# A change to a kernel

A Trainium2 kernel in Tile. Each change is traced through the code before it is run; then its result is given, and at the end why.

## The inputs

From the reference program:

~~~python
D_MODEL = 1024
BATCH = 1
SEQ = 512
DEPTH = 1
DEC_BATCH = 8
DEC_SEQ = 1
PAST_LEN = 2048
PAGE_SIZE = 128
HEAD_DIM = 64
ROPE_DIM = HEAD_DIM // 4
ROPE_THETA = 500000.0
DSWA_GROUPS = ((128, 1), (512, 4), (2048, 16))
HEADS_PER_GROUP = 4
N_GROUPS = len(DSWA_GROUPS)
A_HEADS = N_GROUPS * HEADS_PER_GROUP
A_QKV = A_HEADS * HEAD_DIM
A_OUT = HEADS_PER_GROUP * HEAD_DIM
BAND = 128
M_HEADS = 4
M_INNER = D_MODEL
M_DK = M_INNER // M_HEADS
M_DV = M_INNER // M_HEADS
CONV_W = 4
M_CHUNK = 64
D_FF = -(-(8 * D_MODEL) // (3 * 256)) * 256
PLE_DIM = 256
EPS = 1e-6
NEG = -1e30
OFF_AQ = 0
OFF_AK = OFF_AQ + A_QKV
OFF_AV = OFF_AK + A_QKV
OFF_MQ = OFF_AV + A_QKV
OFF_MK = OFF_MQ + M_INNER
OFF_MV = OFF_MK + M_INNER
OFF_MO = OFF_MV + M_INNER
OFF_MI = OFF_MO + M_INNER
OFF_MF = OFF_MI + M_HEADS
OFF_GA = OFF_MF + M_HEADS
OFF_GB = OFF_GA + D_MODEL
IN_COLS = OFF_GB + D_MODEL
kernel_name = 'dilated_swa_mlstm_hybrid_step'
~~~

The reference program's inputs, by name, type and shape:

~~~text
x_prompt: float32 [1, 512, 1024]
x_sample: float32 [8, 1, 1024]
cache_kv_w128: float32 [1, 8, 128, 2, 4, 64]
cache_kv_w512: float32 [1, 8, 512, 2, 4, 64]
cache_kv_w2048: float32 [1, 8, 2048, 2, 4, 64]
state_conv: float32 [1, 8, 3, 2048]
state_C: float32 [1, 8, 4, 256, 256]
state_n: float32 [1, 8, 4, 256]
state_m: float32 [1, 8, 4]
p_prompt: float32 [1, 1, 512, 256]
p_sample: float32 [1, 8, 1, 256]
norm_mix: float32 [1, 1024]
w_in: float32 [1, 1024, 8456]
conv_w: float32 [1, 4, 2048]
conv_b: float32 [1, 2048]
b_igate: float32 [1, 4]
b_fgate: float32 [1, 4]
mh_norm: float32 [1, 4, 256]
w_proj_a: float32 [1, 256, 1024]
w_proj_b: float32 [1, 1024, 1024]
w_out: float32 [1, 1024, 1024]
norm_ffn: float32 [1, 1024]
w_gate: float32 [1, 1024, 2816]
w_up: float32 [1, 1024, 2816]
w_down: float32 [1, 2816, 1024]
norm_ple: float32 [1, 1024]
w_ple_gate: float32 [1, 1024, 1024]
w_ple_proj: float32 [1, 256, 1024]
norm_final: float32 [1024]
~~~

## The kernel

This version passes the check below. Parts that the changes do not touch are left out, as marked.

~~~python
import bisect
from contextlib import ExitStack
from itertools import cycle
import numpy as np
import concourse.bass as bass
from concourse import mybir
F32 = mybir.dt.float32
F32R = mybir.dt.float32r
AF = mybir.ActivationFunctionType
ALU = mybir.AluOpType
AX = mybir.AxisListType
PSUM = bass.MemoryType.PSUM
DRAM = bass.MemoryType.DRAM
TP, TS = 512, 8
# ... lines 15 to 18 left out
NFF = 22
# ... lines 20 to 29 left out
        sb = ctx.enter_context(tc.tile_pool(name="sb", bufs=1))
# ... lines 31 to 34 left out
PAR = {
    "A": dict(LIM=1.8, SLACK=1.5, THIN=0.8, BIAS=0.3, EVLIM=2.0, PLIM=0.3),
    "B": dict(LIM=0.8, SLACK=0.51, THIN=0.8, BIAS=0.24, EVLIM=1.97, PLIM=0.01),
    "C": dict(LIM=1.59, SLACK=0.52, THIN=0.8, BIAS=0.02, EVLIM=2.16, PLIM=0.5),
    "D": dict(LIM=1.28, SLACK=1.14, THIN=0.8, BIAS=0.32, EVLIM=1.71, PLIM=0.38),
}
class Clock:
    LAT = dict(pe=0.25, act=0.17, dve=0.15, pool=0.15)
    WINDOW = 3.413
    def __init__(self):
        self.t = dict(pe=0.0, act=0.0, dve=0.0, pool=0.0, sp=0.0, hw=0.0, dma=0.0)
        self.slot, self.count, self.wr, self.rd = {}, {}, {}, {}
        self.thin, self.table = 0.0, None
        self.held = []
        self.end, self.busy, self.slow = self.WINDOW, 0.0, 1.0
    def keys(self, ap):
        n = ap.tensor.name
        k = self.slot.get(n, n)
        if k[0] != "pp":
# ... lines 54 to 61 left out
        self.slot[tile.tensor.name] = (tag, i % bufs)
        return tile
    def cost(self, eng, op, out, aps, args):
# ... lines 65 to 86 left out
        per = dict(tensor_tensor=0.00235, tensor_scalar=0.0037,
# ... lines 88 to 106 left out
    def last(self, d, k, eng):
        return max((t for e, t in d.get(k, {}).items() if e != eng), default=0.0)
    def start(self, eng, outs, ins):
        s = self.t[eng]
        for x in ins:
            for k in self.keys(x):
                s = max(s, self.last(self.wr, k, eng))
        for x in outs:
            for k in self.keys(x):
                s = max(s, self.last(self.wr, k, eng), self.last(self.rd, k, eng))
# ... lines 117 to 132 left out
    def emit(self, eng, op, args, kw):
        aps = [x for x in list(args) + list(kw.values()) if hasattr(x, "tensor")]
        outs = [aps[0]]
        if "accum_out" in kw:
            outs.append(kw["accum_out"])
        if op == "tensor_tensor_reduce":
            outs.append(args[-1])
# ... lines 140 to 155 left out
    def ready(self, x):
        return max(self.last(self.wr, k, None) for k in self.keys(x))
    def idle(self, tag, i, bufs):
        k = (tag, i % bufs)
        return max(self.last(self.wr, k, None), self.last(self.rd, k, None))
class Engine:
    def __init__(self, ck, name, e):
        self.ck, self.name, self.e = ck, name, e
    def __getattr__(self, op):
        fn = getattr(self.e, op)
        def call(*args, **kw):
            fn(*args, **kw)
            self.ck.emit(self.name, op, args, kw)
        return call
def _body(nc, a, const, sb, psp, drp):
# ... lines 171 to 179 stand in the diff
        w = WIDTH.get(tag, 520)
        if tag in used:
            used[tag] += 1
        return ck.new(sb.tile(list(shape or (128, w)), dt, name=name, tag=tag, bufs=NB[tag]), tag, NB[tag])
    def small(n, name):
        return tl("sm" if n <= 4 else "sm48", name, (128, n))
    def pair():
        used["pp"] += 1
        return ck.new(psp.tile([128, 2, 512], F32, name="pp", tag="pp", bufs=2), "pp", 2)
    def bank(shape=(128, 512)):
        used["b1"] += 1
        return ck.new(psp.tile(list(shape), F32, name="b1", tag="b1", bufs=4), "b1", 4)
    def f(x):
        return x.bitcast(F32)
    def p2(x):
        return x.rearrange("p (a b) -> p a b", a=2)
    def free(n, tag):
        used[tag] -= n
    P = dict(PAR["A"])
    def on(engs, *tiles, lim=None, **rooms):
        engs = engs.split()
        def ok():
            for tag, n in rooms.items():
                if tag in used and used[tag] + n > NB[tag]:
                    return False
            now = ck.t["pe"]
            for tag, n in rooms.items():
                i = ck.count.get(tag, 0)
                if any(ck.idle(tag, i + j, NB[tag]) > now + P["SLACK"] for j in range(n)):
                    return False
            if engs[0] == "pe":
                t = now
            else:
                t = min(ck.t[e] for e in engs)
                if t > now + (P["LIM"] if lim is None else lim):
                    return False
                t = max(t, now) + 0.1
            return all(ck.ready(x) <= t for x in tiles)
        return ok
    class Cycle:
        def __init__(self, tags):
            self.tags, self.i = tags, 0
        def next(self, n):
            return [self.tags[(self.i + k) % len(self.tags)] for k in range(n)]
# ... lines 224 to 226 left out
    class Procs:
        def __init__(self):
            self.evs, self.live = [], []
        def spawn(self, gen, first=False):
            (self.evs if first else self.live).append([None, gen])
        def run(self):
            for q in (self.evs, self.live):
                for p in list(q):
                    while p[0] is None or p[0]():
                        try:
                            p[0] = next(p[1])
# ... lines 238 to 240 left out
    pr = Procs()
    idle = [0]
    def stall():
        t = ck.t["pe"]
        feed()
        pr.run()
# ... lines 247 to 253 left out
    def store(dst, src, then=None):
# ... lines 255 to 259 left out
        pr.spawn(g())
    def pick(names, op, out, ins):
        def end(n):
            aps = [out] + ins
            s, cost = ck.start(n, [out], ins), ck.cost(n, op, out, aps, ())
            if ck.shares(n, op, aps):
                s, _ = ck.port(s, cost)
            return s + cost + (P["BIAS"] if n == "dve" else 0.0)
        return min(names, key=end)
    ENG = dict(act=S_, dve=V, pool=G_)
# ... lines 270 to 279 left out
        V.scalar_tensor_tensor(dst, x, sc, y, op0=op0, op1=op1)
# ... lines 281 to 292 left out
    def split(hi, lo, src, scale=None):
        if scale is None:
# ... lines 295 to 297 left out
        if pick(("act", "dve"), "tensor_scalar", hi, [src]) == "act":
            S_.activation(hi, src, AF.Copy, scale=scale)
        else:
            V.tensor_scalar(hi, src, scale, None, op0=ALU.mult)
        stt(lo, src, scale, f(hi), ALU.mult, ALU.subtract)
    def hl(src, tag, name, scale=None, w=520):
        hi = tl(tag, name + "h", (128, w), F32R)
        lo = tl(tag, name + "l", (128, w), F32R)
        split(hi, lo, src, scale)
        return hi, lo
    jobs, order = [], []
    order_pos = [0]
    copies = []
    for g, w in enumerate(WINS):
        for b in range(8):
            for r0 in range(0, w - 1, 256):
                copies.append((g, b, r0, min(w - 1, r0 + 256)))
    copies.reverse()
    def cache_copy():
        if copies:
            g, b, r0, r1 = copies.pop()
            SP.dma_start(a[f"kvout{g}"][b, r0:r1], a[f"cache{g}"][b, r0 + 1:r1 + 1])
    def job(chunks, rhs, evac, M=128, group=None, half=None, keep=None):
        j = dict(chunks=chunks, rhs=rhs, evac=evac, M=M, keep=keep, halves=(0, 1) if half is None else (half,), nk=sum(c[2] for c in chunks), i=0)
        jobs.append(j)
        if group is None:
            order.extend((j, c) for c in range(len(chunks)))
        return j
    def group(js):
        n = max(len(j["chunks"]) for j in js)
        for c in range(n):
            order.extend((j, c) for j in js if c < len(j["chunks"]))
    PRODS = {1: ("11", "B11"), 2: ("12", "B21"), 3: ("S4", "B22"), 4: ("22", "T4"), 5: ("S1", "T1"),
             6: ("S2", "T2"), 7: ("S3", "T3")}
    WLAST = {"11": 5, "12": 4, "21": 5, "22": 6}
    def wino(src, rhs, evac, nk=4, early=False):
        j = dict(src=src, rhs=rhs, evac=evac, nk=nk, raw={}, ps={}, tags=wraws[0], p5=not early,
                 seq=(1, 5, 2, 6, 3, 7, 4) if early else (1, 2, 6, 5, 3, 7, 4))
        j["load"] = {0: ("11",), 1: ("21", "22"), 2: ("12",)} if early else {0: ("11",), 1: ("12",), 2: ("21", "22")}
        order.extend((j, c) for c in range(7))
    def product(j, n, engs="dve", *tiles, **kw):
        return lambda: n in j["ps"] and on(engs, j["ps"][n], *tiles, lim=P["EVLIM"], **kw)()
    def pieces(t0, t1, tags, out, lim=None, there=None):
        (b11, b12), (b21, b22) = ([t[:, s] for s in HS] for t in (t0, t1))
        p = {}
        out.append(p)
        def part(x, *names):
            yield on("act dve", x, lim=lim)
            w = [tl(next(tags), "piece", (128, 520), F32R) for _ in names]
            if len(w) == 1:
                w = [w[0][:, s] for s in HS]
            split(*w, x)
            for n, s in zip(names, HS):
                p[n] = tuple(w) if len(names) == 1 else (w[0][:, s], w[1][:, s])
        yield on("dve pool", t0, lim=lim, z=2)
        ta, tb = tl("z", "ta", (128, 520)), tl("z", "tb", (128, 520))
        (s1, s3), (s2, s4) = ([t[:, s] for s in HS] for t in (ta, tb))
        sub(s1, b12, b11)
        yield from part(b11, "B11")
        if there:
            yield from part(s1, "T1")
            yield there
        yield on("dve pool", t1, lim=lim)
        sub(s3, b22, b12)
        yield from part(t1, "B21", "B22")
        yield on("dve pool", ta, lim=lim)
        add(s2, s3, b11)
        yield on("dve pool", tb, lim=lim)
        sub(s4, b21, s2)
        if there:
            yield from part(tb, "T2", "T4")
            yield from part(s3, "T3")
        else:
            yield from part(ta, "T1", "T3")
            yield from part(tb, "T2", "T4")
        free(2, "z")
# ... lines 374 to 378 left out
            V.tensor_tensor(out, x, j["ps"][n], op=ALU.add)
# ... lines 380 to 401 left out
    def onto(j, a, b, half=False):
        a0, a1 = (a[:, s] for s in HS)
        b0 = b[:, HS[0]]
        left = [2]
        def into(x, y):
            yield on("dve pool", x, y)
            add(x, x, y)
            left[0] -= 1
            if not left[0]:
                free(1, "y")
        def sum_up():
            yield product(j, 1, "dve", a)
            if half:
                stt(a0, j["ps"][1], 0.5, a0, ALU.mult, ALU.add)
            else:
                V.tensor_tensor(a0, a0, j["ps"][1], op=ALU.add)
        yield product(j, 1, "act dve", y=1)
        uv = tl("y", "uv")
        u, v = (uv[:, s] for s in HS)
        if half:
            S_.activation(u, j["ps"][1], AF.Copy, scale=0.5)
        else:
            copy(u, j["ps"][1])
        yield from sum_up()
        free(1, "b1")
        yield from plus(j, 2, a0, a0, half)
        yield from plus(j, 6, u, u, half)
        yield from plus(j, 5, v, u, half)
        pr.spawn(into(a1, v))
        pr.spawn(into(b, uv))
        yield from plus(j, 3, a1, a1, half)
        yield from plus2(j, 7, b, half)
        yield from plus(j, 4, b0, b0, half)
        yield lambda: not left[0]
# ... lines 436 to 438 left out
    def dma_chunk():
# ... lines 440 to 449 left out
        src, _, n = j["chunks"][ci]
# ... lines 451 to 454 left out
        raw = tl("raw", "raw", (128, 4, 128))
# ... lines 456 to 498 left out
    def split_chunk():
        c = split_at[0]
        j, ci = order[c]
        if "src" in j:
            split_at[0] += 1
            raw = j["raw"][PRODS[j["seq"][ci]][0]]
# ... lines 505 to 514 left out
        raw = raws.pop(c)[:, :n, :M]
        hi = tl(next(keeptags) if key else "hi", "whi", (128, 4, 128), F32R)
        lo = tl(next(keeptags) if key else "lo", "wlo", (128, 4, 128), F32R)
# ... lines 518 to 521 left out
    def feed(force=False):
        while split_at[0] < min(len(order), order_pos[0] + 3):
# ... lines 524 to 528 left out
            raw = weights_in(c)
# ... lines 530 to 536 left out
    def dense_to(end):
        for c in range(order_pos[0], end):
# ... lines 539 to 549 left out
            src, k0, n = j["chunks"][ci]
# ... lines 551 to 574 left out
        order_pos[0] = end
    def wino_product(j, ci, c):
# ... lines 577 to 582 left out
        ps = bank()[:, :TH]
# ... lines 584 to 587 left out
        hi, lo = parts.pop(c)
        r, nk = j["r"], j["nk"]
# ... lines 590 to 608 left out
    gmix, gffn, gple, gfin = (par[:, 8 * i:8 * i + 8] for i in range(4))
# ... lines 610 to 622 left out
    HS = [slice(h * TH, h * TH + TH) for h in range(2)]
# ... lines 624 to 651 left out
    def gate_rows(gt):
# ... lines 653 to 655 left out
        V.tensor_scalar(gt, gt, gbias, None, op0=ALU.add)
        ig = gt[0:4]
        lf, fz, ab, ez, nz = (rows4(n) for n in ("lf", "fz", "ab", "ez", "nz"))
        bcs, uu, cm, mt, wkr = (rows4(n) for n in ("bcs", "uu", "cm", "mt", "wkr"))
        bcs, uu, cm, wkr = (t[:, :TP] for t in (bcs, uu, cm, wkr))
# ... lines 661 to 664 left out
        S_.activation(ez, ab, AF.Exp, scale=-1.0)
        yield on("dve", ez)
        V.tensor_scalar(ab, ez, 2.0, None, op0=ALU.add)
# ... lines 668 to 671 left out
        V.tensor_tensor(nz, ez, ab, op=ALU.mult)
        yield on("dve")
        V.tensor_tensor(ez, nz, nz, op=ALU.mult)
# ... lines 675 to 680 left out
        V.scalar_tensor_tensor(ab, ab, 1.0, nz, op0=ALU.add, op1=ALU.mult)
        V.tensor_scalar(fz, fz, 0.0, None, op0=ALU.min)
# ... lines 683 to 689 left out
        V.tensor_tensor_scan(cm, uu, uu, 0.0, op0=ALU.max, op1=ALU.max)
# ... lines 691 to 724 left out
    def ev_rope(kind, g, i):
        def gen(ps):
            yield on("dve", rC, rS, ps, lim=P["EVLIM"], z=1)
            z = tl("z", "z")
            sw = tl("sw", "sw")
            V.stream_shuffle(p2(sw), ps, SW)
            V.tensor_tensor(p2(z), ps, p2(rC), op=ALU.mult)
            free(1, "pp")
            yield on("dve pool", sw)
            mul(sw, sw, rS)
            yield on("dve pool", sw, z)
            add(z, z, sw)
            if g == 0:
                yield on("act dve", z, G=2)
                hi, lo = (tl("G", "qk"[kind] + x, (128, TP), F32R) for x in "hl")
                split(hi, lo, z[:, :TP])
                attn[kind, g, i] = hi, lo
            else:
                yield on("act dve", z, G=1)
                t = tl("G", "qk"[kind] + "r", (128, TP))
                copy(t.rearrange("p (r j) -> p r j", r=4), z[:, :TP].rearrange("p (j r) -> p r j", r=4))
                attn[kind, g, i] = t,
            G_.tensor_copy((qs, ks)[kind][:, i, g], z[:, TP:])
            if kind == 1:
                yield on("sp", z)
                SP.dma_start(a["kT"][2 * g + i], z)
            free(1, "z")
        return gen
    def ev_va(g, i):
        def gen(ps):
            yield on("act dve", ps, lim=P["EVLIM"], z=1)
            z = tl("z", "z")
            copy(p2(z), ps)
            free(1, "pp")
            G_.tensor_copy(vs[:, i, g], z[:, TP:])
            yield on("sp", z)
            SP.dma_start(a["vT"][2 * g + i], z)
            yield on("pe", z, cstA, b1=1, G=1)
            v = tl("G", "v", (128, 4, 128))
            bk = bank((128, 4, 128))
            for b in range(4):
                PE.transpose(bk[:, b], z[:, b * 128:(b + 1) * 128] if g == 0 else z[:, b:TP:4], ident)
            free(1, "z")
            yield on("act dve", bk)
            copy(v, bk)
            free(1, "b1")
            attn[2, g, i] = v
# ... lines 772 to 784 left out
    def ev_conv(h, w, dt):
        m = 8 * w + 2 * h + dt
        def gen(ps):
            if w == 0 and dt == 1:
                pr.spawn(load_wkb(h))
            yield on("act dve", ps, lim=P["EVLIM"], zc=1, yc=1)
            zc = tl("zc", "zc")
            y = tl("yc", "yc")
            zs = zc[:, ZO:ZC].rearrange("p (b j) -> p b j", j=4)
            copy(p2(zc[:, 3:523]), ps)
            free(1, "pp")
            G_.memset(zc[:, 0:3], 0.0)
            G_.tensor_copy(zs[:, :, 0:3], cst_s[:, m])
            G_.tensor_copy(zs[:, :, 3], zc[:, TP + 3:TP + 11])
            yield on("act", zc)
            S_.activation(y, zc[:, 0:ZC - 3], AF.Identity, scale=cw[:, m, 0:1], bias=cw[:, m, 4:5])
            for j in range(1, 4):
                yield on("dve", y)
                stt(y, zc[:, j:j + ZC - 3], cw[:, m, j:j + 1], y, ALU.mult, ALU.add)
            yield on("act", y)
            G_.tensor_copy(convo[:, m, 0:3], zc[:, TP:TP + 3])
            G_.tensor_copy(convo[:, m, 3:27].rearrange("p (b j) -> p b j", j=3), zs[:, :, 1:4])
            S_.activation(zc[:, 0:ZC - 3], y, AF.Tanh, scale=0.5)
            yield on("dve", zc)
            stt(y, zc[:, 0:ZC - 3], 1.0, y, ALU.add, ALU.mult)
            free(1, "zc")
            sc = (0.5, 1.0 / 32)[w]
            yield on("act dve", y, G=2)
            ml["qk"[w], h, dt] = hl(y[:, :TP], "G", "m" + "qk"[w], scale=sc, w=512)
            G_.tensor_scalar(qkm[:, h, w, dt], y[:, ZO:ZC - 3:4], sc, None, op0=ALU.mult)
            if w == 0:
                free(1, "yc")
            else:
# ... lines 818 to 823 left out
                yield on("pe", kw, b1=1, WK=2)
                hi = tl("WK", "kwh", (128, 4, 128), F32R)
                lo = tl("WK", "kwl", (128, 4, 128), F32R)
# ... lines 827 to 829 left out
                free(1, "yc")
# ... lines 831 to 834 left out
        return gen
    def ev_vm(h, vt):
        def gen(ps):
            yield on("act dve", ps, lim=P["EVLIM"], z=1)
            z = tl("z", "z")
            copy(p2(z), ps)
            free(1, "pp")
            G_.tensor_copy(vm[:, h, vt], z[:, TP:])
            if vt == 0:
                yield on("pe", z, b1=1, G=4)
                ml["vt", h] = [tuple(tl("G", n, (128, 2, 256), F32R) for n in ("vmh", "vml")) for _ in range(2)]
            else:
                yield lambda: ("vt", h) in ml
                yield on("pe", z, b1=1)
            bk = bank((128, 4, 128))
            for s in range(4):
                PE.transpose(bk[:, s], z[:, s * 128:(s + 1) * 128], ident)
            free(1, "z")
            yield on("act dve", bk)
            for q, (hi, lo) in enumerate(ml["vt", h]):
                c = slice(128 * vt, 128 * vt + 128)
                split(hi[:, :, c], lo[:, :, c], bk[:, 2 * q:2 * q + 2])
            free(1, "b1")
            ml["v", h, vt] = True
        return gen
    def ev_tanh(tag, key, scaled=True):
        room = {tag: 1} if tag in used else {}
        def gen(ps):
            if tag in ("P1", "P2"):
                yield lambda: ("loads", 3) in flag
            if scaled:
                yield on("act", ps, lim=P["EVLIM"], **room)
                t = tl(tag, "th", (128, 520))
                S_.activation(p2(t), ps, AF.Tanh, scale=0.5)
                free(1, "pp")
            else:
                yield lambda: "r0" in flag
                yield on("dve", rb, lim=P["EVLIM"], **room)
                t = tl(tag, "th", (128, 520))
                V.tensor_tensor(p2(t), ps, p2(rb), op=ALU.mult)
                free(1, "pp")
                yield on("act", t)
                S_.activation(t, t, AF.Tanh, scale=0.5)
            ml[key] = t
        return gen
    oas = const.tile([128, 2, 8], F32, name="oas")
    oaf = {}
    def attn_unit(i, lay, blk, P, o_sb, st):
        qs_ = slice(blk * 128, blk * 128 + 128)
        if lay == 0:
            k0 = max(0, blk - 1)
            n = (blk - k0 + 1) * 128
            parts = [(0, slice(k0 * 128, k0 * 128 + n), 0, n)]
            mask = cstA[:, C_M0 + 256 - n:C_M0 + 256]
            vals = [(0, k) for k in range(k0, blk + 1)]
# ... lines 890 to 894 left out
        ops = [t for g, *_ in parts for c in (0, 1) for t in attn[c, g, i]]
        nmx = st[:, 0, :, blk]
        for hh in range(2):
# ... lines 898 to 909 left out
            V.tensor_tensor_reduce(P[:, hh, :n], sc[:, :n], mask, 1.0, -3.0e38, ALU.add, ALU.max,
# ... lines 911 to 913 left out
        for hh in range(2):
            yield on("act", st)
            S_.activation(P[:, hh, :n], P[:, hh, :n], AF.Exp, scale=0.125, bias=nmx[:, hh:hh + 1],
                          accum_out=st[:, 1, hh, blk:blk + 1])
        nb = len(vals)
        yield on("pe", P, b1=1, y=1)
        pt = tl("y", "pt", (128, 2, 2, 128))
        bk = bank((128, 2, 2, 128))
        for hh in range(2):
            for b in range(nb):
                PE.transpose(bk[:, hh, b], P[:, hh, b * 128:(b + 1) * 128], ident)
        free(1, f"P{1 + blk % 2}")
# ... lines 926 to 937 left out
        yield on("act dve", o)
        copy(o_sb[:, blk], o)
        free(1, "b1")
        done[i] = done.get(i, 0) + 1
        if done[i] == 8:
            free(11, "G")
    done = {}
    def one(n, name):
# ... lines 946 to 952 stand in the diff
                tag = f"P{1 + blk % 2}"
                yield on("pe", attn[0, 0, i][0], **{tag: 1})
                P = tl(tag, "P", (128, 2, 256))
                pr.spawn(attn_unit(i, lay, blk, P, o_sb[lay], st[lay]))
        yield lambda: done.get(i, 0) == 8
        yield on("dve", *st, y=1)
        E = tl("y", "E", (128, 512))
        V.tensor_copy(E.rearrange("p (j r) -> p j r", r=4), ident.unsqueeze(2).to_broadcast([128, 128, 4]))
# ... lines 961 to 973 left out
        V.tensor_reduce(nat.rearrange("p q c h -> p (q c h)"), t.rearrange("p (a r) -> p a r", r=4),
                        axis=AX.X, op=ALU.add)
# ... lines 976 to 988 left out
        for lay in range(2):
            V.tensor_tensor(ex[:, lay], ex[:, lay], nm, op=ALU.mult)
# ... lines 991 to 998 left out
        for lay, w in enumerate((ex[:, 0], w1.rearrange("p h r -> p r h"))):
            yield on("dve", w1)
            x = o_sb[lay].rearrange("p b (h d) -> p b h d", h=2)
            V.tensor_tensor(x, x, w.unsqueeze(3).to_broadcast([128, 4, 2, 64]), op=ALU.mult)
        free(1, "b1")
        yield on("pe", *o_sb, b1=2)
        bks = [bank((128, 4, 128)) for lay in range(2)]
        for lay in range(2):
# ... lines 1007 to 1013 stand in the diff
        V.tensor_tensor(ofv, bks[1].rearrange("p r j -> p j r"), ofv, op=ALU.add)
        free(2, "b1")
        oaf[i] = of
    def attn_sample():
        dq = drp.tile([8, 3, 2, 128], F32, name="dq")
        for j in range(2):
            yield on("pe", qs, b1=1, y=1)
            bk = bank((8, 3, 128))
# ... lines 1022 to 1032 left out
        def load(g, bp, kv):
            t = tl("S", "kvb", (128, 2, 256))
# ... lines 1035 to 1037 left out
        def load_q(g, bp):
            t = tl("S", "qb", (128, 2, 256))
# ... lines 1040 to 1042 left out
        yield on("sp", dq, S=4)
        nxt = (load(*seq[0], 0), load_q(*seq[0]))
        for n, (g, bp) in enumerate(seq):
            kb, qb = nxt
            if n + 1 < len(seq):
                yield on("sp", S=2)
# ... lines 1049 to 1052 left out
            V.tensor_reduce(sall[:, g, 2 * bp:2 * bp + 2], kb.rearrange("p b (h d) -> p b h d", h=4),
                            axis=AX.X, op=ALU.add)
            free(2, "S")
        yield on("sp", S=3)
# ... lines 1057 to 1060 left out
        V.tensor_tensor(pqv, qs, ks, op=ALU.mult)
# ... lines 1062 to 1085 left out
        V.tensor_reduce(mx[0:32], scf, axis=AX.X, op=ALU.max)
        V.tensor_scalar(mx[0:32], mx[0:32], -0.125, None, op0=ALU.mult)
        yield on("act", mx)
        S_.activation(scf, scf, AF.Exp, scale=0.125, bias=mx[0:32], accum_out=den[0:32])
# ... lines 1090 to 1112 left out
        V.tensor_tensor(twv, ow, vs, op=ALU.mult)
        free(1, "b1")
        V.tensor_reduce(oas, twv.rearrange("p i g b -> p i b g"), axis=AX.X, op=ALU.add)
        for bp in range(4):
            yield on("pe", *vb, b1=1)
            pv = bank((128, 2, 2, 2))
            for b in range(2):
                for i in range(2):
                    c = (2 * bp + b) * 4 + 2 * i
                    yield on("pe", pT)
                    yield lambda: ck.t["pe"] > ck.thin + P["THIN"]
# ... lines 1124 to 1127 left out
            free(3, "S")
            if bp < 3:
                yield on("sp", S=3)
# ... lines 1131 to 1139 left out
    def mlstm_sample(h):
        yield lambda: all(("k", h, dt) in ml for dt in range(2)) and "rows" in flag
        yield on("pe", qkm, b1=1, S=1)
        bk = bank((8, 2, 2, 128))
        rows = tl("S", "mrows", (8, 2, 256))
# ... lines 1145 to 1153 left out
        free(1, "S")
# ... lines 1155 to 1159 left out
        def load_qk(b):
            qb, kb = tl("P1", "qb", (128, 2, 256)), tl("P2", "kb", (128, 2, 256))
# ... lines 1162 to 1164 left out
        def load_c(b):
            ct = tl("S", "ct", (128, 2, 256))
# ... lines 1167 to 1213 left out
        V.tensor_tensor(nn, nn, tv, op=ALU.add)
# ... lines 1215 to 1228 left out
    def mlstm_prompt(h):
# ... lines 1230 to 1251 left out
        S_.activation(emb, emb, AF.Exp, scale=-1.0)
# ... lines 1253 to 1294 left out
        for vt in range(2):
# ... lines 1296 to 1311 left out
            hm = tl("hm", "hm")
# ... lines 1313 to 1334 left out
        hi, lo = (tl("y", "sqh" + x, (128, 512), F32R) for x in "hl")
# ... lines 1336 to 1339 left out
        PE.matmul(bk, onesr, hi, start=True, stop=False)
        PE.matmul(bk, onesr, lo, start=False, stop=True)
# ... lines 1342 to 1345 left out
        def sample_part():
# ... lines 1347 to 1351 left out
            S_.activation(da[:, TP:], dns[:, 0:8], AF.Square, scale=EPS ** 0.5)
# ... lines 1353 to 1373 left out
        free(2, "hm")
        free(2, "cm")
# ... lines 1376 to 1380 left out
    X0, X = (lambda: xs0), (lambda: xs)
    def j_w(m, evac):
        job(std("w_in", m), X, evac)
# ... lines 1384 to 1389 left out
    def j_mo(h, vt):
        j_w(42 + 2 * h + vt, ev_tanh("OB", ("og", h, vt)))
    group([job([(a["wg"][:, 0:4], 0, 4), (a["wg"][:, 4:8], 4, 4)], X0, ev_gates, M=36, group=1),
           job(std("w_in", 42), X0, ev_tanh("OB", ("og", 0, 0), False), group=1)])
    for m in (1, 2):
        job(std("w_in", 42 + m), X0, ev_tanh("OB", ("og", m // 2, m % 2), False))
    n_pre = len(order)
# ... lines 1397 to 1415 left out
    RING = ("zc", "yc", "P1", "P2")
# ... lines 1417 to 1419 left out
    n_win = len(order)
    SP.dma_start(par, a["par"])
    xr = [tl("G", f"xr{k}") for k in range(KD)]
# ... lines 1423 to 1436 left out
    X0T = ["WK"] * 4 + ["S"] * 5 + ["P1"] * 2 + ["P2"] * 2 + ["cm"] * 2 + ["hm"]
    x0tags = iter(X0T)
    def prep():
        for k in range(KD):
            yield on("act dve", xr[k], par)
            parts = [tl(next(x0tags), "x0", (128, 520), F32R) for _ in range(2)]
            split(*parts, xr[k], gmix[:, k:k + 1])
            xs0.append(parts)
    def renorm(src, gain, tag, out):
        for k in range(KD):
# ... lines 1447 to 1449 left out
            pr.spawn(norm_parts(t, tag, out))
    def norm_parts(t, tag, out):
        yield on("act dve", t)
        out.append(hl(t, tag, "xn"))
        free(1, "y")
    def first_norm():
# ... lines 1456 to 1466 left out
        yield from renorm(xr, gmix, "X", xs)
        free(8, "G")
        yield lambda: order_pos[0] >= n_pre
        for t in X0T:
            free(1, t)
    pr.spawn(prep())
    pr.spawn(first_norm())
# ... lines 1474 to 1480 left out
    for c in "apm":
        if c == "a":
            pr.spawn(chain(attn_prompt(0), attn_prompt(1)))
        elif c == "p":
            pr.spawn(chain(*[mlstm_prompt(h) for h in range(4)]))
        else:
            pr.spawn(ms())
    oa = []
    def mk_oa():
        yield lambda: 1 in oaf and "oas" in flag and "state3" in flag
        for i in range(2):
            yield on("act dve", oaf[i], WK=2)
            hi = tl("WK", "oah", None, F32R)
            lo = tl("WK", "oal", None, F32R)
            split(hi[:, :TP], lo[:, :TP], oaf[i])
            split(hi[:, TP:], lo[:, TP:], oas[:, i])
            oa.append((hi, lo))
    mhh = const.tile([128, 8], F32, name="mhh")
    V.tensor_scalar(mhh, mh, 0.5, None, op0=ALU.mult)
    obp, mixp = [], []
    def mk_ob():
        yield lambda: all((n, 3, t) in ml for n in ("q", "k", "v", "kw") for t in range(2))
        tags = iter(["G"] * 21 + ["S"] * 5 + ["hm"] * 2)
        for h in range(4):
            yield lambda: ("ob", h) in ml
            og = [ml["og", h, vt] for vt in range(2)]
            for vt in range(2):
                yield on("act", og[vt])
                k = 2 * h + vt
# ... lines 1510 to 1516 stand in the diff
            ta = ml["g", 0, m]
            yield on("dve", ta, lim=P["EVLIM"])
            V.scalar_tensor_tensor(p2(ta), p2(ta), 1.0, ps, op0=ALU.add, op1=ALU.mult)
            free(1, "pp")
            flag["ta", m] = True
        return gen
    def ev_pb(q):
        def mixed(t, m):
# ... lines 1525 to 1532 left out
        def gen(j):
            yield product(j, 1, "act dve", y=2)
            uv, c = tl("y", "uv"), tl("y", "c")
            yield from rows(j, c, uv)
            pr.spawn(mix_pieces(c, uv, q), first=True)
            yield from mixed(c, 2 * q)
            yield from rows_more(j, uv)
            yield from mixed(uv, 2 * q + 1)
        return gen
    def mix_pieces(c, uv, q):
        second = lambda: ("mix", 2 * q + 1) in flag
        yield lambda: ("mix", 2 * q) in flag and (q == 3 or second()) and (q == 0 or order_pos[0] >= n_gates[0])
        yield from pieces(c, uv, mixtags, mixp, None, second if q == 3 else None)
# ... lines 1546 to 1550 left out
    wok["cA"] = lambda: "scores" in flag and "oas" in flag and ("ns", 3) in ml and 1 in oaf
    wok["WK"] = lambda: order_pos[0] >= n_pa
    def j_pa(m):
        job([(a["w_pa"][m], 0, 2)], OA, ev_pa(m))
    j_pa(0)
    j_pa(1)
    for q in range(4):
# ... lines 1558 to 1560 left out
        n_pa = len(order)
        wino(pair_src("w_pb", q), lambda: obp, ev_pb(q))
# ... lines 1563 to 1566 left out
        if q == 1:
            n_gates.append(len(order))
    hres, xs2, xs3 = [], [], []
    ssq = {}
    def add_sq(x, name, w=520):
        yield on("act pool", x, y=1)
        sq = tl("y", "sq")[:, :w]
        square(sq, x)
        yield on("dve pool", sq)
        n, acc = ssq.get(name, (0, sq))
        if n:
            add(acc, acc, sq)
            free(1, "y")
        ssq[name] = n + 1, acc
# ... lines 1581 to 1584 left out
    def ev_out(q):
        def gen(j):
            ht = [xres.pop(m) for m in (2 * q, 2 * q + 1)]
            yield from onto(j, *ht, half=True)
            for m, t in zip((2 * q, 2 * q + 1), ht):
                load_xres(m + 4)
                hres.append(t)
                yield on("act dve", t)
                xs2.append(hl(t, "G", "x2", scale=gffn[:, m:m + 1]))
                yield from add_sq(t, "r2")
        return gen
    def load_xres(m):
        if m < 8:
            xres[m] = tl("OB", "h1")
            SP.dma_start(xres[m], xT[:, m])
    wraws[0] = Cycle(["WK"] * 4 + ["rp"] * 2 + ["cA", "cB"])
    for q in range(4):
# ... lines 1602 to 1608 stand in the diff
    NPRE = 3
    def ev_gate(j):
        def gen(ps):
            yield lambda: "r2" in flag
            yield on("dve", rb, lim=P["EVLIM"], y=1)
            sg = tl("y", "sg")
            V.tensor_tensor(p2(sg), ps, p2(rb), op=ALU.mult)
            free(1, "pp")
            yield on("act", sg)
            S_.activation(sg, sg, AF.Silu)
            sgs[j] = sg
        return gen
    def ev_up(j):
        def gen(ps):
            yield lambda: j in sgs
            yield on("dve", sgs[j], ps, lim=P["EVLIM"], hf=1)
            us = hid_tile()
            V.tensor_tensor(p2(us), ps, p2(sgs.pop(j)), op=ALU.mult)
            free(1, "pp")
            free(1, "y")
            yield on("dve pool", us, rb)
            mul(us, us, rb)
            hf.append(us)
        return gen
    def ev_gu(j):
        yield product(j, 1, "act dve", y=2)
        uv, sg = tl("y", "uv"), tl("y", "sg")
        yield from rows(j, sg, uv)
        yield on("act", sg)
        S_.activation(sg, sg, AF.Silu)
        yield from rows_more(j, uv)
        yield on("dve pool", uv, sg, hf=1)
        t = hid_tile()
# ... lines 1642 to 1663 stand in the diff
        if n < NPRE:
            js = [job(std("w_gate", n), X2, ev_gate(n), group=1), job(std("w_up", n), X2, ev_up(n), group=1)]
            if n == 0:
                group(js)
            else:
                for q in js:
                    group([q])
# ... lines 1671 to 1692 stand in the diff
    def load_pe():
        for k in range(2):
            yield on("sp", z=1)
# ... lines 1696 to 1702 stand in the diff
            yield on("act dve", ps)
            t = tl(next(ppttags), "ppt", (128, 520))
            copy(p2(t), ps)
            free(1, "pp")
            ppt[m] = t
        return gen
    sq_last = [], []
    def gained(m, hm):
        yield on("act", hm, lim=0.0)
        S_.activation(hm, hm, AF.Copy, scale=gfin[:, m:m + 1])
    def ev_pg(m, h):
        def gen(ps):
            ps = ps[:, h]
            yield lambda: "r3" in flag
            yield on("dve", rb, lim=P["EVLIM"], z=1)
            gs = tl("z", "gs3")[:, :TH]
            V.tensor_tensor(gs, ps, rb[:, HS[h]], op=ALU.mult)
            free(1, "pp")
            yield on("act", gs)
            S_.activation(gs, gs, AF.Tanh, scale=0.5)
            if m == 7:
                S_.activation(warm, eps_t, AF.Sqrt)
            yield on("dve", gs, ppt[m])
            stt(gs, gs, 1.0, ppt[m][:, HS[h]], ALU.add, ALU.mult)
            hm = hres[m][:, HS[h]]
            yield on("dve", gs)
            stt(hm, gs, 0.5, hm, ALU.mult, ALU.add)
            free(1, "z")
            if m < 6:
                yield from add_sq(hm, ("r4", h), TH)
                pr.spawn(gained(m, hm))
            else:
                yield on("dve", hm, y=1)
                sq = tl("y", "sql")[:, :TH]
                V.tensor_tensor(sq, hm, hm, op=ALU.mult)
                sq_last[h].append(sq)
                yield on("dve", hm)
                V.tensor_scalar(hm, hm, gfin[:, m:m + 1], None, op0=ALU.mult)
        return gen
    def last_norm(h):
# ... lines 1743 to 1754 left out
        S_.activation(rl, bk[:, :TH], AF.Sqrt, scale=1.0 / 1024, bias=eps_t)
        yield on("dve", rl)
        V.reciprocal(rl, rl)
        free(1, "b1")
        for m in range(8):
            yield on("dve pool", rl, hres[m])
            hm = hres[m][:, HS[h]]
            mul(hm, hm, rl)
# ... lines 1763 to 1769 stand in the diff
        for m in range(8):
            job(std("w_pg", m), X3, ev_pg(m, h), half=h, keep=("pg", m))
            if h == 0 and m + 2 < 8:
                job([(a["w_pp"][m + 2], 0, 2)], PEI, ev_pp(m + 2))
    pr.spawn(mk_oa())
    pr.spawn(mk_ob())
    dense_to(n_win)
    P.update(PAR["B"])
    dense_to(n_out - 30)
# ... lines 1779 to 1782 left out
    pr.spawn(xres_ahead())
    dense_to(n_out)
    P.update(PAR["C"])
    SP.dma_start(a["conv"], convo)
    SP.dma_start(a["n"], nout)
    def norm2():
        yield from next_norm("r2")
        tags = iter(["X"] * 16 + ["S"] * 5 + ["hm"] * 2 + ["P1"] * 2 + ["P2"] * 2 + ["cm"])
        for k in range(4):
            yield on("dve", rb, y=2)
            ts = [tl("y", "xn") for _ in range(2)]
            for t, q in zip(ts, (k, k + 4)):
                V.scalar_tensor_tensor(t, hres[q], gffn[:, q:q + 1], rb, op0=ALU.mult, op1=ALU.mult)
# ... lines 1796 to 1805 stand in the diff
    rb2 = tl("y", "rb2")
    for h in range(2):
        pr.spawn(last_norm(h))
    dense_to(len(order))
    while pr.evs or pr.live:
        stall()
    while copies:
        cache_copy()
def _rope():
    c = np.zeros((2, 128, 520), np.float32)
    half = 8
    inv = np.power(500000.0, -np.arange(half, dtype=np.float64) / half).astype(np.float32)
    pos = np.concatenate([np.arange(512), np.full(8, 2048)]).astype(np.float32)
    ang = (pos[:, None] * inv[None, :]).astype(np.float32).astype(np.float64)
    cos, sin = np.cos(ang).T.astype(np.float32), np.sin(ang).T.astype(np.float32)
# ... lines 1821 to 1827 left out
def _consts():
    c = np.zeros((128, 640), np.float32)
    d = np.zeros((128, C_N), np.float32)
    qi, kj = np.arange(128)[:, None], np.arange(128)[None, :]
    neg = np.float32(-1e30)
    c[:, C_M0:C_M0 + 128] = np.where(kj >= qi, 0, neg)
    c[:, C_M0 + 128:C_M0 + 256] = np.where(kj <= qi, 0, neg)
    c[:, C_M12:C_M12 + 128] = np.where(kj <= qi, 0, neg)
    c[:, C_M12 + 128:C_M12 + 256] = np.where((kj <= qi) & ((qi - kj) % 4 == 0), 0, neg)
    d[:, C_R4:C_R4 + 4] = qi % 4 == np.arange(4)
    d[:, C_Z:C_Z + 224] = np.arange(224) == 96 + qi // 4
    c[:, C_ID:C_ID + 128] = np.eye(128)
# ... lines 1840 to 1846 left out
def _tiles(w, nk=4):
    K, N = w.shape
    t = w.reshape(K // (128 * nk), nk, 128, N // 128, 128)
    return np.ascontiguousarray(t.transpose(3, 0, 2, 1, 4))
def _layout(i):
    d = {}
    x = np.concatenate([i["x_prompt"][0], i["x_sample"][:, 0]], 0)
    d["xT"] = np.ascontiguousarray(x.reshape(520, 8, 128).transpose(2, 1, 0))
    p = np.concatenate([i["p_prompt"][0, 0], i["p_sample"][0, :, 0]], 0)
    d["pT"] = np.ascontiguousarray(p.reshape(520, 2, 128).transpose(2, 1, 0))
    par = np.zeros((128, 152), np.float32)
    for n, name in enumerate(("norm_mix", "norm_ffn", "norm_ple", "norm_final")):
        par[:, 8 * n:8 * n + 8] = i[name].reshape(8, 128).T
    cwb = np.concatenate([i["conv_w"][0], i["conv_b"]], 0)
# ... lines 1861 to 1868 left out
    w = i["w_in"][0]
    d["w_in"] = _tiles(np.concatenate([w[:, :6400], w[:, 6408:]], 1))
    wg = np.zeros((128, 8, 36), np.float32)
    g8 = w[:, 6400:6408].reshape(8, 128, 8).transpose(1, 0, 2)
    wg[:, :, 0:4], wg[:, :, 32:36] = g8[:, :, 0:4], g8[:, :, 4:8]
    d["wg"] = wg
    d["w_pa"] = _tiles(i["w_proj_a"][0], 2)[:, 0]
    for n, name in (("w_pb", "w_proj_b"), ("w_out", "w_out")):
        d[n] = _tiles(i[name][0].reshape(4, 2, 128, 1024).transpose(1, 0, 2, 3).reshape(1024, 1024))
    d["w_gate"] = _tiles(i["w_gate"][0])
    d["w_up"] = _tiles(i["w_up"][0])
    wd = _tiles(i["w_down"][0], 22)[:, 0]
    d["w_down"] = np.ascontiguousarray(wd[:, :, [0, 2, 4, 6, 1, 3, 5, 7, 8, 10, 12, 14, 9, 11, 13, 15, 16, 18, 20, 17, 19, 21]])
    d["w_pg"] = _tiles(i["w_ple_gate"][0])
    d["w_pp"] = _tiles(i["w_ple_proj"][0], 2)[:, 0]
    for g, wn in enumerate(WINS):
        d[f"cache{g}"] = np.ascontiguousarray(i[f"cache_kv_w{wn}"].reshape(8, wn, 512))
    d["sconv"] = np.ascontiguousarray(i["state_conv"][0].reshape(8, 3, 16, 128).transpose(3, 2, 0, 1))
    d["sn"] = np.ascontiguousarray(i["state_n"][0].reshape(8, 4, 2, 128).transpose(3, 1, 2, 0))
    d["sC"] = np.ascontiguousarray(
        i["state_C"][0].reshape(8, 4, 256, 2, 128).transpose(1, 0, 4, 3, 2))
    return d
_OUT = {
    "y": (8, 128, 520), "kT": (6, 128, 520), "vT": (6, 128, 520),
# ... lines 1893 to 1896 left out
def _results(o):
# ... lines 1898 to 1901 left out
    kv = np.stack([k, v], 1)
    for g, w in enumerate(WINS):
        keep = min(w, 512)
        out.append(kv[512 - keep:512, :, g][None, None])
        new = kv[512:, :, g].reshape(8, 1, 2, 4, 64)
        out.append(np.concatenate([o[f"kvout{g}"].reshape(8, w - 1, 2, 4, 64), new], 1)[None])
    cv = o["conv"]
    out.append(cv[:, :, 0:3].transpose(2, 1, 0).reshape(3, 2048)[None, None])
    out.append(cv[:, :, 3:].reshape(128, 16, 8, 3).transpose(2, 3, 1, 0).reshape(8, 3, 2048)[None])
    out.append(o["C_p"].reshape(4, 256, 256)[None, None])
    out.append(o["C_s"].transpose(1, 0, 4, 3, 2).reshape(8, 4, 256, 256)[None])
    n = o["n"].transpose(3, 1, 2, 0).reshape(9, 4, 256)
    out.append(n[0][None, None])
    out.append(n[1:][None])
    out.append(o["m_p"].reshape(1, 1, 4))
    out.append(o["m_s"].T[None])
    return tuple(np.ascontiguousarray(t) for t in out)
# ... lines 1919 to 1926 left out
def kernel(**inputs):
# ... lines 1928 to 1930 left out
    d = _layout({k: np.asarray(v) for k, v in inputs.items()})
# ... lines 1932 to 1935 left out
~~~

## The check

Each version is built for the chip and then run in the instruction-level simulator with its race detector on. The run must end, and the outputs must be finite and agree with the reference within bounds. A version can fail by a data race, a semaphore race, a deadlock, NaN or inf, wrong values, a read of memory that it has not written, or a refusal by the build. The simulator fills memory that was never written with NaN and refuses most reads of bytes that still belong to an earlier tile. Tile gives a tile its slot at its first write; tiles of one tag take their slots in the order in which the code first writes them, while other ready work may be reordered; a deadlock over slots is found when the kernel is built. The race detector takes semaphore waits and drains, with what follows from them, as order. Queue order serves between TensorE's matmuls and transposes, except in the row-tile case below; on another engine it does not order a compute instruction's write after an earlier compute instruction's read, whatever the distance. It also counts as data races, when nothing orders them, two engines on one PSUM bank and 32-partition quadrant, reads included; two matmuls from different row tiles of one tiling mode into one bank and quadrant; and two Pool instructions in which different Q7 cores both read or both write the same 16 partitions, the cores being counted from each operand's start partition. A wait on an engine's compute instruction covers its earlier compute instructions. Most reads of SBUF or PSUM bytes last written under another tensor's name are refused, padding included.

## Change 1, to the kernel above

~~~diff
--- before.py
+++ after.py
@@ -171,9 +171,9 @@
     ck = Clock()
     V, S_, G_, PE, SP = (Engine(ck, n, e) for n, e in (
         ("dve", nc.vector), ("act", nc.scalar), ("pool", nc.gpsimd), ("pe", nc.tensor), ("sp", nc.sync)))
-    NB = dict(raw=3, hi=3, lo=3, S=5, X=16, G=21, WK=4, OB=8, z=3, sw=1, rp=2, cA=1, cB=1, zc=2, yc=2, y=4,
-              P1=2, P2=2, cm=2, on=4, W0=2, W1=2, W2=2, W3=2, hm=2, sm=4, sm48=4,
-              pp=2, b1=4, hf=5)
+    NB = dict(raw=3, hi=3, lo=3, S=5, X=16, G=21, WK=4, OB=8, z=3, sw=1, rp=2, cA=1, cB=1, zc=2, yc=2, y=4, op=2,
+              P1=2, P2=2, cm=2, on=2, W0=2, W1=2, W2=2, W3=2, hm=2, sm=4, sm48=4,
+              pp=2, b1=4, hf=3)
     WIDTH = dict(cA=640, cB=512, W1=384, W2=256, W3=128, raw=512, hi=512, lo=512, zc=ZC, yc=ZC - 3)
     used = dict.fromkeys(("pp", "G", "WK", "b1", "z", "y", "zc", "yc", "S", "P1", "P2", "cm", "hm", "hf"), 0)
     def tl(tag, name, shape=None, dt=F32):
@@ -946,7 +946,7 @@
         return sb.tile([128, n], F32, name=name, tag=name, bufs=1)
     def attn_prompt(i):
         yield lambda: all((k, g, i) in attn for k in range(3) for g in range(3))
-        o_sb = [tl("on", "o_sb", (128, 4, 128)) for lay in range(2)]
+        o_sb = [tl(tag, "o_sb", (128, 4, 128)) for tag in ("on", "op")]
         st = [sb.tile([128, 2, 2, 4], F32, name="st", tag="st", bufs=4) for lay in range(2)]
         for lay in range(2):
             for blk in range(4):
@@ -1007,7 +1007,7 @@
             for b in range(4):
                 PE.transpose(bks[lay][:, b], o_sb[lay][:, b], ident)
         yield on("act dve", bks[0])
-        of = tl("on", "oaf", (128, 512))
+        of = tl(("on", "op")[i], "oaf", (128, 512))
         copy(of, bks[0].rearrange("p b c -> p (b c)"))
         yield on("dve", of, bks[1])
         ofv = of.rearrange("p (j r) -> p j r", r=4)
@@ -1510,7 +1510,7 @@
                 S_.activation(og[vt], og[vt], AF.Copy, scale=mhh[:, k:k + 1])
             yield on("act dve", og[1], **(dict(G=7) if h < 3 else dict(S=5, hm=2)))
             yield from pieces(*og, tags, obp)
-    mixtags = iter(["on"] * 4 + ["sw"] + ["W0"] * 2 + ["cm"] * 2 + ["X"] * 16 + ["G"] * 3)
+    mixtags = iter(["on"] * 2 + ["op"] * 2 + ["sw"] + ["W0"] * 2 + ["cm"] * 2 + ["X"] * 16 + ["G"] * 3)
     def ev_pa(m):
         def gen(ps):
             yield lambda: ("g", 0, m) in ml
@@ -1602,7 +1602,7 @@
         wino(pair_src("w_out", q), lambda: mixp, ev_out(q), early=q == 0)
     n_out = len(order)
     hf, sgs = [], {}
-    hftags = cycle(["on"] * 4 + ["sw"])
+    hftags = cycle(["on"] * 2 + ["sw"])
     def hid_tile():
         used["hf"] += 1
         return tl(next(hftags), "hid", (128, 520))
@@ -1642,22 +1642,25 @@
         mul(t, uv, sg)
         free(2, "y")
         hf.append(t)
-    xp, hp = [], [[], [], []]
-    DTAGS = ["G"] * 21 + ["zc"] * 2 + ["yc"] * 2 + ["W0"] * 2 + ["cm"]
-    def hid_pieces():
-        tags = iter(DTAGS * 2 + ["X"] * 16 + ["S"] * 5)
-        for i in range(NFF // 2):
-            yield lambda: len(hf) > 2 * i + 1 and order_pos[0] >= marks[i // 4]
-            yield from pieces(hf[2 * i], hf[2 * i + 1], tags, hp[i // 4], P["PLIM"])
-            free(2, "hf")
-    def ev_down(q, last):
-        def gen(j):
-            yield from onto(j, hres[2 * q], hres[2 * q + 1])
+    xp, hp = [], []
+    RUNS = ((0, 7), (7, 7), (14, 8))
+    def hid_parts():
+        ring = (["zc"] * 2 + ["yc"] * 2 + ["W0"] * 2 + ["op"] * 2 + ["G"] * 20) * 2
+        tags = iter(ring[:42] + ["X"] * 2)
+        for i in range(NFF):
+            yield lambda: len(hf) > i and order_pos[0] >= (marks["x2"] if 4 <= i < 14 else marks[i - 14] if 14 <= i < 21 else 0)
+            yield on("act dve", hf[i], lim=P["PLIM"])
+            hp.append(hl(hf[i], next(tags), "hp"))
+            free(1, "hf")
+    def ev_down(m, last):
+        def gen(ps):
+            yield on("dve", hres[m], ps, lim=P["EVLIM"])
+            V.tensor_tensor(p2(hres[m]), p2(hres[m]), ps, op=ALU.add)
+            free(1, "pp")
             if last:
-                for m in (2 * q, 2 * q + 1):
-                    yield on("act dve", hres[m])
-                    xs3.append(hl(hres[m], "G", "x3", scale=gple[:, m:m + 1]))
-                    yield from add_sq(hres[m], "r3")
+                yield on("act dve", hres[m])
+                xs3.append(hl(hres[m], "G", "x3", scale=gple[:, m:m + 1]))
+                yield from add_sq(hres[m], "r3")
         return gen
     X2, X3 = (lambda: xs2), (lambda: xs3)
     def j_gu(n):
@@ -1671,22 +1674,30 @@
             return
         wino({f"{r + 1}{k + 1}": a[w][n, k] for r, w in enumerate(("w_gate", "w_up")) for k in range(2)},
              lambda: xp, ev_gu)
-    def j_down(p):
-        nk = 4 if p < 2 else 3
-        for q in range(4):
-            wino({f"{r + 1}{k + 1}": a["w_down"][2 * q + r, :, 8 * p + nk * k:8 * p + nk * k + nk]
-                  for r in range(2) for k in range(2)}, lambda: hp[p], ev_down(q, p == 2), nk)
-    marks = []
+    def j_down(p, m):
+        k0, n = RUNS[p]
+        job([(a["w_down"][m, :, k:min(k + 4, k0 + n)], k - k0, min(4, k0 + n - k)) for k in range(k0, k0 + n, 4)],
+            lambda: Run(k0), ev_down(m, p == 2))
+    class Run:
+        def __init__(self, k0):
+            self.k0 = k0
+        def __len__(self):
+            return len(hp) - self.k0
+        def __getitem__(self, k):
+            return hp[self.k0 + k]
+    marks = {}
+    downs = [(p, m) for p in range(2) for m in range(8)]
     for n in range(NFF):
-        if n == 10:
-            j_down(0)
-            marks.append(len(order))
         j_gu(n)
         if n == NPRE - 1:
-            marks.append(len(order))
-    marks.append(len(order))
-    j_down(1)
-    j_down(2)
+            marks["x2"] = len(order)
+        if n >= 8:
+            for p, m in [downs.pop(0) for _ in range(2 if n in (9, 15) else 1) if downs]:
+                j_down(p, m)
+                if m == 7:
+                    marks.update({RUNS[p][0] + i: len(order) for i in range(RUNS[p][1])})
+    for p, m in downs + [(2, m) for m in range(8)]:
+        j_down(p, m)
     n_down = len(order)
     pe = []
     ppt = {}
@@ -1696,7 +1707,7 @@
             t = tl("z", "pt")
             SP.dma_start(t, a["pT"][:, k])
             yield on("act dve", t)
-            pe.append(hl(t, "on", "pe"))
+            pe.append(hl(t, ("on", "op")[k], "pe"))
             free(1, "z")
     def ev_pp(m):
         def gen(ps):
@@ -1763,7 +1774,7 @@
             store(a["y"][m][:, HS[h]], hres[m][:, HS[h]])
     PEI = lambda: pe
     ppttags = iter(["hm"] * 2 + ["P1"] * 2 + ["P2"] * 2 + ["W0"] * 2)
-    keeptags = iter(["zc"] * 2 + ["yc"] * 2 + ["cm"] * 2 + ["G"] * 5 + ["S"] * 5 + ["X"] * 16)
+    keeptags = iter(["S"] * 5 + ["X"] * 14 + ["cm"] * 2 + ["zc"] * 2 + ["yc"] * 2 + ["G"] * 5 + ["rp"] * 2)
     for m in range(2):
         job([(a["w_pp"][m], 0, 2)], PEI, ev_pp(m))
     for h in range(2):
@@ -1796,10 +1807,10 @@
             yield from pieces(*ts, tags, xp)
             free(2, "y")
     pr.spawn(norm2())
-    pr.spawn(hid_pieces())
-    dense_to(marks[2])
+    pr.spawn(hid_parts())
+    dense_to(n_down - 16)
     P.update(PAR["D"])
-    dense_to(n_down - 12)
+    dense_to(n_down - 6)
     pr.spawn(load_pe())
     dense_to(n_down)
     pr.spawn(next_norm("r3"))
~~~

### Trace

1. Hunks in order.
 - `NB`: adds `op=2`; `on` 4→2; `hf` 5→3.
 - `attn_prompt`: the two `o_sb` take tags `on` and `op`; `of` takes `("on", "op")[i]`.
 - `mixtags`: `on`*4 becomes `on`*2 + `op`*2.
 - `hftags`: cycle of `on`, `on`, `sw`.
 - `hid_pieces` becomes `hid_parts` (plain hi/lo pairs), and `ev_down` becomes a per-m PSUM pair add.
 - `j_down`: Winograd products become plain `job`s over `RUNS`, with slices of `a["w_down"]`; `Run`, `marks` as a dict, and `downs` interleaved from n=8.
 - `load_pe` uses `on`/`op`; `keeptags` is reordered with `rp`; the `dense_to` boundaries move.
 - `_layout` has no hunk.

2. SBUF space. The old `on` had 4 slots and the new `on` and `op` have 2 each, all 520 wide by default. Growth is zero.

3. Attention slots. attn_prompt(0) writes on#0, op#0, and `of` = on#1. attn_prompt(1) writes on#2, op#1, and `of` = op#2. on#2 needs on#0, which the transposes of unit 0 read last. op#2 needs op#0, likewise finished. on#1 stays live beside on#2, which fits two slots. `mk_oa` reads both `of` tiles, and `mixtags` takes its two `on` and two `op` tiles after that. `chain(attn_prompt(0), attn_prompt(1))` closes the order.

4. The `hf` ring. Can the three hidden slots stop the producer? hf[0..2] come from the dense n=0..2 jobs. `hid_parts` gates i=0..3 with 0, so they drain before the mark. i=4..13 need `marks["x2"]`, set after n=2. hf[3] reuses the slot of hf[0] only after `free(1, "hf")`. No cycle.

5. `hid_parts` tags. One ring is 2+2+2+2+20 = 28 tags, doubled to 56 and cut to 42, plus two `X`: 44 tags for 22 pairs.
 - i=0..3 take zc, yc, W0, op. i=4..13 take twenty G.
 - i=14..17 take zc, yc, W0, op again, and are gated by `marks[0..3]`, the end of run 0 at n=14.
 - i=18..20 take six G, gated by `marks[4..6]`. These need the spare slot and those of i=4..6, all of run 0.
 - i=21 takes X. hf[21] exists only after the last gate/up products, so the `xp` tiles are finished.
 
 For xs3, sixteen G tiles meet six live ones in 21 slots. Fifteen are free, and the sixteenth is xs3[7]'s lo, written after the matmuls of down(2,7). This closes too.

6. `Run` and `downs`. n=8 pops one job, n=9 two, n=10..14 one each (8 in total, (0,7) at n=14), n=15 two, n=16..21 one each: 16 in all. `len(hp) - self.k0` for run 1 is asked after run 0 has used seven parts, and for run 2 after fourteen, so by the printed order a negative length does not appear. The lines of `dense_to` that use `rhs` are left out.

7. `load_pe` starts with six chunks left (three of the eight run-2 jobs, two chunks each). pe[1] takes `op`, whose two slots hold hp[17], still read by down(2,7). Could that deadlock? The first write of pe[1] waits for those reads. The downs do not read pe. No dependency runs from down(2,7) back to pe[1]. The wait costs time but has no visible cycle.

8. `keeptags`: 5+14+2+2+2+5+2 = 32, against 8 m × 2 chunks × 2 tiles = 32. X holds hp[21] in two of 16 slots and leaves 14. rp's raws were read last by gate/up 20. Closed.

9. `ev_down`: `V.tensor_tensor(p2(hres[m]), p2(hres[m]), ps, op=ALU.add)` has one PSUM and one SBUF input and an fp32 output. The Trainium skill's PSUM page allows VectorE at most one tensor input from PSUM, so this is legal.

10. Which weight rows meet which hidden block? `_layout` builds `wd = _tiles(i["w_down"][0], 22)[:, 0]`, of shape (8, 128, 22, 128) with K tiles in natural order on axis 2. It then stores `wd[:, :, [0,2,4,6,1,3,5,7,8,10,12,14,9,11,13,15,16,18,20,17,19,21]]`. Position 1 therefore holds K tile 2, position 4 holds K tile 1, and position 20 holds K tile 19.

11. The old reader matched that. For p=0 it sliced positions 0..3 (tiles 0,2,4,6) as k=0 and positions 4..7 (tiles 1,3,5,7) as k=1, against `pieces(hf[2 * i], hf[2 * i + 1], ...)`, so even blocks met even tiles. For p=2 with nk=3, positions 16..18 are tiles 16,18,20 and 19..21 are tiles 17,19,21. That agrees as well.

12. The new reader, run by hand.
 - p=0, m=0: RUNS[0]=(0,7) gives slices 0:4 and 4:7, with local k 0 and 4. Position k is multiplied by `hp[0 + k]`. Position 1 (tile 2) meets hp[1], position 2 (tile 4) meets hp[2], position 4 (tile 1) meets hp[4].
 - p=1: k0=7, slices 7:11 and 11:14. Position 9 (tile 10) meets hp[9], and position 12 (tile 9) meets hp[12].
 - p=2: slices 14:18 and 18:22. Position 14 (tile 13) meets hp[14], and position 21 (tile 21) meets hp[21], one of the few that agree.

13. Is hp itself permuted to compensate? `hp.append(hl(hf[i], next(tags), "hp"))` takes i in ascending order. hf is filled by `j_gu(n)` for n = 0..21 with `std("w_gate", n)` or `a[w][n, k]`, and w_gate and w_up come from plain `_tiles` without an index list. So hp[i] is natural block i, and nothing printed undoes the permutation. The old pairing in step 11 required natural hf as well.

14. Only positions 0, 7, 8, 15, 16 and 21 keep their own tile. The other sixteen of 22 multiply a foreign weight block. The product is finite, shapes agree and all memory is written, so no NaN and no refusal arises. The error enters every `hres[m]`, then xs3 and the final `y`.

15. Weighing. Slots, counts and operand legality close on the printed lines, with some risk left over pe[1]'s early `op` write and the unseen use of `Run`. The certain fault on every schedule is the unmatched order of `w_down`. The forecast is a run that ends with finite but wrong `y`.

Verdict before the run: it gives wrong values (chance of passing: 4 in 100).

### Result

The version deadlocked.

~~~text
DeadlockException: Deadlock detected!
Tile raw_9267 (needed by I-9268, InstDMACopy from kernel.py::167) is waiting for a slot of tag 'WK' of pool 'sb' (bufs=4); all of that tag's slots are held by raw_8880, raw_8882, raw_8884, raw_8886.
Tile hph_9019 (needed by I-9021, InstTensorCopy from kernel.py::167) is waiting for a slot of tag 'zc' of pool 'sb' (bufs=2); all of that tag's slots are held by hph_8851, hpl_8852.
If the tiles on a line above must be live at the same time, raise bufs= for their tag or give some of them another tag.
  line 1944, in kernel: _build(nc, d, _tile.TileContext)
  line 1936, in _build: with tile_context(nc) as tc:
~~~

## Trying a fix

The message's second line is the root. `hl` calls `tl` twice with one tag, but `hid_parts` passes `next(tags)` once per block from a list with one entry per tile. So `hph_8851` and `hpl_8852`, which are hp[0], fill both `zc` slots, and the second `zc` entry makes hp[1] ask for them again as `hph_9019`. Down job (0,0) reads hp[0] and hp[1], so neither can move. The `WK` line is likely the jam behind it: the raws 8880 to 8886 keep their slots while the products stall. Step 5 counted 44 tags for 22 pairs, yet only 22 are drawn. The list needs one entry per pair; taking every second entry gives step 5's layout. Steps 10 to 14's `w_down` order is a further fault of the change and is mended by storing natural order.

~~~diff
--- before.py
+++ after.py
@@ -1647,5 +1647,5 @@
     def hid_parts():
         ring = (["zc"] * 2 + ["yc"] * 2 + ["W0"] * 2 + ["op"] * 2 + ["G"] * 20) * 2
-        tags = iter(ring[:42] + ["X"] * 2)
+        tags = iter((ring[:42] + ["X"] * 2)[::2])
         for i in range(NFF):
             yield lambda: len(hf) > i and order_pos[0] >= (marks["x2"] if 4 <= i < 14 else marks[i - 14] if 14 <= i < 21 else 0)
@@ -1890,5 +1890,5 @@
     d["w_up"] = _tiles(i["w_up"][0])
     wd = _tiles(i["w_down"][0], 22)[:, 0]
-    d["w_down"] = np.ascontiguousarray(wd[:, :, [0, 2, 4, 6, 1, 3, 5, 7, 8, 10, 12, 14, 9, 11, 13, 15, 16, 18, 20, 17, 19, 21]])
+    d["w_down"] = np.ascontiguousarray(wd)
     d["w_pg"] = _tiles(i["w_ple_gate"][0])
     d["w_pp"] = _tiles(i["w_ple_proj"][0], 2)[:, 0]
~~~

The list becomes zc, yc, W0, op, ten G, zc, yc, W0, op, three G, X: 22 entries, one per `hl` call. Each reuse then comes behind its mark, and G needs 20 slots, then six freed ones. Natural weight order matches `hp[k0 + k]`. No space is added. The remaining risk is pe[1], which asks for `op` while hp[17] is still read, and any order in the left-out lines; the patch should more likely pass than not. Chance of passing: 77 in 100.

The patched version passed the check.

The pass confirms the two edits together; neither was run alone, the wrong values were never seen in a run, and no chip was used. The patch cures the fault for the check and keeps the plain down jobs whole. The forecast's "then six freed ones" is one too many: with `G=21` and twenty taken, one slot is spare and five must be freed. The `WK` reading rests on left-out lines, as its "likely" says.

## Why change 1 failed

The rule comes from `hl`: its two `tl` calls share one `tag`, so each `next(tags)` there spends two slots. Before the change, `pieces` called `tl(next(tags), "piece", ...)` once per tile, which suited a list with one entry per tile. Emission gave no warning, because `yield on("act dve", hf[i], lim=P["PLIM"])` asks for no tag room.

The second rule is that the stored order of the K tiles must be the order in which the reader pairs them with hidden blocks. The old slices of `w_down` took the even tiles and then the odd ones, as the Winograd pairs needed.

On a chip. The build stops while the instructions are being ordered, so no program exists and nothing reaches a chip.

The trace in hindsight. Step 5 counted the 44 entries correctly but assumed two draws per pair. The draws would have been zc, zc, yc, yc, W0, W0, op, op and fourteen `G`. Step 4's "No cycle" looked at `hf` slots only, and its claim that blocks 0 to 3 drain before the mark is false: hp[1] waits for the `zc` slots of hp[0], so hf[1] is not drained. Steps 7 and 8 inherit the error: before the patch, hp[17] and hp[21] would both draw `G`, not `op` and `X`. In the patched version they take the tags those steps name, and step 7's reading that pe[1]'s wait closes no cycle held in the build.

Steps 10 to 14 stand by the printed code, but the build stopped before any value could show it. Step 15 ranked that fault first because the slot fault was missed.

To carry over. When a tag list is consumed by a helper that allocates a pair, count tiles per `next()` from the helper's body and replay the draws against `bufs`. For each pair that finds its slots full, ask whether the last reader of the tiles that hold them also needs the new pair, or comes behind something that does.
